# A change to a kernel

A Trainium2 kernel in Tile for eight cores. Each change is traced through the code before it is run; then its result is given, and at the end why.

## The inputs

From the reference program:

~~~python
D_MODEL = 2048
BATCH = 1
SEQ = 256
DEPTH = 1
ATT_HEAD_DIM = 64
ATT_Q_HEADS = 16
ATT_KV_HEADS = 4
ATT_GROUP = ATT_Q_HEADS // ATT_KV_HEADS
WINDOW = 128
ATT_BLOCK = WINDOW
ATT_WIDTH = ATT_Q_HEADS * ATT_HEAD_DIM
KV_WIDTH = ATT_KV_HEADS * ATT_HEAD_DIM
POOL_WINDOWS = (2, 4, 8, 16)
POOL_GROUPS = len(POOL_WINDOWS)
POOL_WIDTH = D_MODEL // 2
POOL_GROUP_DIM = POOL_WIDTH // POOL_GROUPS
D_INNER = D_MODEL
SSM_HEAD_DIM = 64
SSM_HEADS = D_INNER // SSM_HEAD_DIM
SSM_GROUPS = 4
HEADS_PER_GROUP = SSM_HEADS // SSM_GROUPS
D_STATE = 128
CONV_K = 4
CHUNK = 128
CONV_CH = D_INNER + 2 * SSM_GROUPS * D_STATE
N_BRANCH = 3
D_FF = -(-8 * D_MODEL // (3 * 256)) * 256
EPS = 1e-6
IN_WIDTHS = (ATT_WIDTH, KV_WIDTH, KV_WIDTH, POOL_WIDTH, D_INNER, CONV_CH, SSM_HEADS, N_BRANCH * D_MODEL)
IN_COLS = sum(IN_WIDTHS)
kernel_name = 'hybrid_gated_swa_pool_ssd_block'
_drawn_inputs = setup_float32
def setup_float32(seed: int = 0) -> dict:
    key = jax.random.key(0)
    ks = jax.random.split(key, 24)
    f32 = jnp.float32
    def nrm(k, shape, scale):
        return jax.random.normal(k, shape, f32) * scale
    dt0 = jnp.exp(jax.random.uniform(ks[6], (DEPTH, SSM_HEADS), f32, np.log(1e-3), np.log(1e-1)))
    dt_bias = dt0 + jnp.log(-jnp.expm1(-dt0))
    a_log = jnp.log(jax.random.uniform(ks[7], (DEPTH, SSM_HEADS), f32, 1.0, 16.0))
    return {
        'x': nrm(ks[0], (BATCH, SEQ, D_MODEL), 1.0),
        'ln1_w': 1.0 + nrm(ks[1], (DEPTH, D_MODEL), 0.05),
        'w_in': nrm(ks[2], (DEPTH, D_MODEL, IN_COLS), D_MODEL ** -0.5),
        'attn_sink': nrm(ks[3], (DEPTH, ATT_Q_HEADS), 0.5),
        'conv_w': nrm(ks[4], (DEPTH, CONV_K, CONV_CH), CONV_K ** -0.5),
        'conv_b': nrm(ks[5], (DEPTH, CONV_CH), 0.02),
        'dt_bias': dt_bias,
        'a_log': a_log,
        'd_skip': 1.0 + nrm(ks[8], (DEPTH, SSM_HEADS), 0.1),
        'ssm_norm_w': 1.0 + nrm(ks[9], (DEPTH, D_INNER), 0.05),
        'pool_w': nrm(ks[10], (DEPTH, POOL_GROUPS, POOL_GROUP_DIM, POOL_GROUP_DIM), POOL_GROUP_DIM ** -0.5),
        'pool_scale': 1.0 + nrm(ks[11], (DEPTH, POOL_WIDTH), 0.1),
        'w_attn_br': nrm(ks[12], (DEPTH, ATT_WIDTH, D_MODEL), ATT_WIDTH ** -0.5),
        'w_pool_br': nrm(ks[13], (DEPTH, POOL_WIDTH, D_MODEL), POOL_WIDTH ** -0.5),
        'w_ssm_br': nrm(ks[14], (DEPTH, D_INNER, D_MODEL), D_INNER ** -0.5),
        'w_out': nrm(ks[15], (DEPTH, D_MODEL, D_MODEL), D_MODEL ** -0.5),
        'ln2_w': 1.0 + nrm(ks[16], (DEPTH, D_MODEL), 0.05),
        'w_gate_up': nrm(ks[17], (DEPTH, D_MODEL, 2 * D_FF), D_MODEL ** -0.5),
        'w_down': nrm(ks[18], (DEPTH, D_FF, D_MODEL), D_FF ** -0.5),
        'final_w': 1.0 + nrm(ks[19], (D_MODEL,), 0.05),
    }
def setup_float32(seed=0):
    import zlib
    import numpy as np
    out = dict(_drawn_inputs(seed))
    spreads = {}
    factors = {'attn_sink': 8.0, 'conv_b': 4.188}
    for name, (base, spread) in spreads.items():
        noise = np.random.default_rng([zlib.crc32(name.encode()), seed]).standard_normal(out[name].shape)
        drawn = base * np.exp(spread * noise) if base else spread * noise
        out[name] = __import__('jax').numpy.asarray(drawn.astype(out[name].dtype))
    for name, factor in factors.items():
        out[name] = (out[name] * factor).astype(out[name].dtype)
    return out
def setup_inputs():
    return {k: jnp.asarray(v).astype(jnp.bfloat16) for k, v in setup_float32(0).items()}
~~~

## The kernel

This version passes the check below. Parts that the changes do not touch are left out, as marked.

~~~python
import numpy as np
import ml_dtypes
from concourse import mybir
import concourse.bass as bass
from concourse.replica_groups import PhysicalAddress, get_dma_mask_from_physical, logical_to_physical_core_id
ALL = ("core_a", "core_b", "hbm")
P = 128
BF = mybir.dt.bfloat16
F32 = mybir.dt.float32
ACTF = mybir.ActivationFunctionType
OP = mybir.AluOpType
EPS = 1e-6
NEG = -1e30
def input_shard_spec():
    return {
        "w_attn_br": (None, None, ALL),
        "w_pool_br": (None, None, ALL),
        "w_ssm_br": (None, None, ALL),
        "w_out": (None, None, ALL),
        "w_down": (None, None, ALL),
        "ln2_w": (None, ALL),
        "ssm_norm_w": (None, ALL),
# ... lines 23 to 31 left out
    ident = (i == j).astype(np.float32)
    tri = (i <= j).astype(np.float32)
# ... lines 34 to 42 left out
def kernel(tc, ins, outs):
    nc = tc.nc
    T = nc.tensor
    V = nc.vector
    A = nc.scalar
    G = nc.gpsimd
    S = nc.sync
# ... lines 50 to 53 left out
    pid = nc.sync.partition_id()
    pidg = nc.gpsimd.partition_id()
    pidv = nc.vector.partition_id()
    ds = bass.ds
# ... lines 58 to 63 left out
    ):
        def ps(shape=(P, 512), dt=F32, tag="ps"):
            return pp.tile(list(shape), dt, name=tag, tag=tag, bufs=5 if tag == "ps" else 3)
        def wtile(name, cols, tag=None, k=16):
            return wp.tile([P, k, cols], BF, name=name, tag=tag or name)
        cst = cp.tile([P, 8 * P], BF, name="cst")
        ident = cst[:, 0:128]
        tri = cst[:, 128:256]
        lst = cst[:, 256:384]
        mask_s = cst[:, 384:512]
        amask = cst[:, 512:896]
        ones = cst[:, 896:1024]
        A.dma_start(out=cst[:, 0:256], in_=ctab[:, :])
        vr1 = cp.tile([16, P], BF, name="vr1")
        G.dma_start(out=vr1[:], in_=ins["ln1_w"][0].rearrange("(k p) -> k p", p=P))
        sqd = cp.tile([P, 2], F32, name="sqd")
        V.memset(sqd[:, 0:1], 1.0)
        V.memset(ones, 1.0)
        epsc = cp.tile([P, 1], F32, name="epsc")
        V.memset(epsc[:], EPS)
        eps4 = cp.tile([P, 1], F32, name="eps4")
        V.memset(eps4[:], 4 * EPS)
        A.activation(sqd[:, 1:2], sqd[:, 0:1], ACTF.Sqrt)
        zw = cp.tile([P, 256], BF, name="zw", tag="fw")
        V.memset(zw[:], 0.0)
        pairv = pidv // 2
        zs = cp.tile([P, 2], BF, name="zs")
        V.tensor_copy(zs[:], zw[:, ds(pairv * 2, 2)])
        pwm = ps((P, 256), tag="pj")
        def warm(n):
            for i in range(n):
                T.matmul(pwm[:], ones, zw[:], start=True, stop=True)
        warm(11)
        x_sb = kp.tile([P, 2, 2048], BF, name="x_sb", tag="big", bufs=1)
# ... lines 98 to 100 left out
        par = pid % 2
        def load(dst, src, pieces):
            n = src.shape[1] // pieces
            for i in range(pieces):
                S.dma_start(out=dst[:, i * n:(i + 1) * n, :], in_=src[:, i * n:(i + 1) * n, :])
        def load_x(c):
            S.dma_start(out=x_sb[:, :, c * 512:(c + 1) * 512], in_=xr_[:, :, c * 512:(c + 1) * 512])
        w_xs = wtile("w_xs", 256, "s0")
        def load_xs(c):
            S.dma_start(out=w_xs[:, 4 * c:4 * c + 4, :], in_=win[:, 4 * c:4 * c + 4, ds(pid * 256 + 4608, 256)])
# ... lines 111 to 124 left out
        def load_g(br):
            load(w_g[br], win[:, :, ds(pid * 256 + (7712 + br * 2048), 256)], 4)
# ... lines 127 to 132 left out
        w_q = wtile("w_q", 128)
        load(w_q, win[:, :, ds(pid * 128, 128)], 4)
        load_g(2)
        pw = cp.tile([P, 2, 128], BF, name="pw")
        S.dma_start(out=pw[:], in_=ins["pool_w"][0][ds(pair, 1), :, ds(par * 128, 128)].rearrange("o (h p) d -> p (o h) d", p=P))
        hj = cp.tile([P, 8], BF, name="hj")
        holds = {}
        for nm in ("w_pb", "w_s1"):
            holds[nm] = wtile("hold_" + nm, 256, nm, 8)
            G.memset(holds[nm][:, 0, 0:1], 0.0)
        wgu_ = ins["w_gate_up"][0].rearrange("(k p) c -> p k c", p=P)
        nhalf = cp.tile([P, 8], F32, name="nhalf")
        G.memset(nhalf[:], -0.5)
        vra = cp.tile([15, P], BF, name="vra")
        vrb = cp.tile([5, P], BF, name="vrb")
# ... lines 148 to 151 left out
        for jj in range(2):
            G.dma_start(out=vra[4 * jj:4 * jj + 4, :], in_=cw[:, ds(pidg * 256 + 128 * jj, 128)])
        G.dma_start(out=vra[12:14, :], in_=cb_[0, ds(pidg * 256, 256)].rearrange("(j p) -> j p", p=P))
        G.dma_start(out=vra[8:12, :], in_=cw[:, ds(bcg_off, 128)])
        G.dma_start(out=vra[14:15, :], in_=cb_[:, ds(bcg_off, 128)])
        smalls = cp.tile([P, 14], BF, name="smalls")
        G.dma_start(out=smalls[:, 0:4], in_=ins["dt_bias"][0].partition_broadcast(P))
        G.dma_start(out=smalls[:, 4:8], in_=ins["a_log"][0].partition_broadcast(P))
        G.dma_start(out=smalls[:, 8:12], in_=ins["d_skip"][0].partition_broadcast(P))
        G.dma_start(out=smalls[:, 12:14], in_=ins["attn_sink"][0].partition_broadcast(P))
        G.dma_start(out=vrb[0:2, :], in_=ins["ssm_norm_w"][0].rearrange("(j p) -> j p", p=P))
        G.dma_start(out=vrb[2:4, :], in_=ins["ln2_w"][0].rearrange("(j p) -> j p", p=P))
        G.dma_start(out=vrb[4:5, :], in_=ins["pool_scale"][:, ds(pidg * 128, 128)])
        band = cp.tile([P, 384], BF, name="band")
        G.dma_start(out=band[:], in_=btab[ds(pairg, 1), :, :].rearrange("o p c -> (o p) c"))
        xr = kp.tile([P, 3, 260], BF, name="xr")
        G.memset(xr[:, :, 0:3], 0.0)
        pwd = cp.tile([P, 1], F32, name="pwd")
        G.tensor_tensor(pwd[:], nhalf[:, 1:2], nhalf[:, 0:1], OP.pow)
        G.tensor_scalar(lst, tri, -1.0, 1.0, OP.mult, OP.add)
        G.tensor_scalar(mask_s, lst, NEG, None, OP.mult)
        G.tensor_tensor(cst[:, 640:768], tri, ident, OP.subtract)
        G.tensor_scalar(cst[:, 512:640], cst[:, 640:768], NEG, None, OP.mult)
        G.tensor_scalar(cst[:, 640:768], cst[:, 640:768], -NEG, NEG, OP.mult, OP.add)
        G.tensor_copy(cst[:, 768:896], cst[:, 512:640])
        def gbuf(name, shape, dt=BF):
            return cp.tile(shape, dt, name=name, tag=name)
        hT = cp.tile([P, 16, 256], BF, name="hT", tag="hT")
        BC = gbuf("BC", [P, 2, 256])
        ap_g = gbuf("ap_g", [P, 2, 8, 256])
        attg = ap_g[:, 0]
        ppl = gbuf("ppl", [P, 2, 256])
        kvx = gbuf("kvx", [P, 2, 128])
        ymg = ap_g[:, 1]
        ssmg = gbuf("ssmg", [P, 8, 512])
        mrgg = gbuf("mrgg", [P, 2, 8, 2, 128])
        h2g = gbuf("h2g", [P, 2, 8, 2, 128])
        ssqg = gbuf("ssqg", [P, 8, 2], F32)
        sq2g = gbuf("sq2g", [P, 8, 2], F32)
        sq3g = gbuf("sq3g", [P, 2, 8], F32)
        shared = [BC[:], attg, ppl[:], kvx[:], ymg, ssmg[:], ssqg[:], *[g[:, th].rearrange("p r j t -> p r (j t)") for g in (mrgg, h2g) for th in range(2)], sq2g[:]]
        AGP = "R p f -> S p R f"
        with tc.collective(replica_groups=[list(range(8))], shared_outs=shared, sems=len(shared)) as cc:
            free_sems = list(cc.sems)
            def gather(dst, src):
                s = free_sems.pop(0)
                inc = cc.remote_dma_broadcast_einops(dst, src, remote_sem=s, repeat=AGP)
                cc.wait_inc(s, inc, acquire=[dst])
            def pair_exchange(dst, src):
                s = free_sems.pop(0)
                n = 0
                for arm in tc.SwitchCoreId([mybir.EngineType.Pool], n=128):
                    rank = arm.logical % 8
                    me = int(arm) % 128
                    n = 0
                    for r in (rank ^ 1, rank):
                        to = logical_to_physical_core_id(arm.logical - rank + r, arm.node_id_4)
                        pa = PhysicalAddress.from_phys(to, node_id=arm.node_id_4)
                        mask = get_dma_mask_from_physical(me, to)
                        n += mask.bit_count()
                        cc.remote_dma(dst[:, rank % 2], src, remote_sem=s, pid=pa.pnc, routing_id=pa.rid, dma_engine_mask=mask)
                cc.wait_inc(s, n, acquire=[dst])
            ss1 = kp.tile([P, 2, 4], F32, name="ss1")
            ln1c = cp.tile([P, 16], F32, name="ln1c")
            pxs = ps((P, 2, 256), tag="pj")
            def pair_mm(p, wt, k0, k1):
                for k in range(k0, k1):
                    for j in range(2):
                        T.matmul(p[:, j, :], wt[:, k, j * 128:(j + 1) * 128], hT[:, k, :], start=(k == 0 and j == 0), stop=(k == 15 and j == 1))
            def stats(c):
                cs = slice(c * 512, (c + 1) * 512)
                junka = kp.tile([P, 512], BF, name="junka", tag="j1")
                A.activation(junka[:], x_sb[:, 0, cs], ACTF.Square, accum_out=ss1[:, 0, c:c + 1])
                junkv = kp.tile([P, 512], BF, name="junkv", tag="j2")
                V.scalar_tensor_tensor(junkv[:], x_sb[:, 1, cs], 1.0, x_sb[:, 1, cs], OP.mult, OP.mult,
                                       accum_out=ss1[:, 1, c:c + 1])
            pts = {}
            def transp(c):
                pts[c] = [ps((P, 2, 256), BF) for _ in range(2)]
                for kk in range(4):
                    for b in range(2):
                        k = c * 4 + kk
                        T.transpose(pts[c][kk // 2][:, kk % 2, b * 128:(b + 1) * 128], x_sb[:, b, k * 128:(k + 1) * 128], ident)
            def evac(c):
                V.tensor_tensor(hT[:, c * 4:c * 4 + 2, :], pts[c][0][:], ln1c[:, c * 4:c * 4 + 2].unsqueeze(2).to_broadcast([P, 2, 256]), OP.mult)
                for kk in range(2, 4):
                    k = c * 4 + kk
                    A.activation(hT[:, k, :], pts[c][1][:, kk - 2, :], ACTF.Copy, scale=ln1c[:, k:k + 1])
            pv = ps((P, 64), BF, tag="pj")
# ... lines 241 to 257 left out
            def diag_rows(name, r, n):
                hi = kp.tile([P, n, 128], BF, name=name + "h", tag="dgh")
                lo = kp.tile([P, n, 128], BF, name=name + "l", tag="dgl")
                for b in range(n):
                    V.tensor_scalar(hi[:, b, :], ident, r[:, b:b + 1], None, OP.mult)
                    V.scalar_tensor_tensor(lo[:, b, :], ident, r[:, b:b + 1], hi[:, b, :], OP.mult, OP.subtract)
                return hi, lo
            def bcast_rows(hi, lo):
                p = ps((P, 256))
                T.matmul(p[:], ones, hi[:], start=True, stop=False)
                T.matmul(p[:], ones, lo[:], start=False, stop=True)
                return p
            ms = kp.tile([P, 2], F32, name="ms")
            V.tensor_reduce(ms[:], ss1[:], mybir.AxisListType.X, OP.add)
            sd = kp.tile([P, 2], F32, name="sd")
            A.activation(sd[:], ms[:], ACTF.Sqrt, bias=epsc[:], scale=1.0 / 2048)
            rstd1 = kp.tile([P, 2], F32, name="rstd1")
# ... lines 275 to 278 left out
            pz = ps((P, 2, 256), tag="pj")
            pair_mm(pz, w_z, 0, 4)
            prb = bcast_rows(dh, dl)
            r1B = kp.tile([P, 256], F32, name="r1B")
# ... lines 283 to 285 left out
            vca = cp.tile([P, 16], F32, name="vca")
            V.tensor_copy(vca[:, 0:15], pva[:, 0:15])
            hv = cp.tile([P, 16], F32, name="hv")
            V.tensor_scalar(hv[:, 0:15], vca[:, 0:15], 0.5, None, OP.mult)
            def r1x(n):
                return r1B[:].unsqueeze(1).to_broadcast([P, n, 256])
            V.tensor_tensor(xr[:, 0:2, 3:259], pxs[:], r1x(2), OP.mult)
            def proj(wt, c0=0, m=128):
                p = ps((P, 256), tag="pj")
                for k in range(16):
                    T.matmul(p[0:m, :], wt[:, k, c0:c0 + m], hT[:, k, :], start=(k == 0), stop=(k == 15))
                return p
            xcT = kp.tile([P, 3, 256], BF, name="xcT")
            def conv(i, E):
                acc = kp.tile([P, 256], F32, name="acc", tag=f"acc{i}")
                E.tensor_scalar(acc[:], xr[:, i, 0:256], hv[:, 4 * i:4 * i + 1], hv[:, 12 + i:13 + i], OP.mult, OP.add)
                for kk in range(1, 4):
                    E.scalar_tensor_tensor(acc[:], xr[:, i, kk:kk + 256], hv[:, 4 * i + kk:4 * i + kk + 1], acc[:], OP.mult, OP.add)
                th = kp.tile([P, 256], BF, name="thc", bufs=2)
                A.activation(th[:], acc[:], ACTF.Tanh)
                E.scalar_tensor_tensor(xcT[:, i, :], th[:], 1.0, acc[:], OP.add, OP.mult)
            conv(0, V)
            zp = kp.tile([P, 2, 256], F32, name="zp")
            V.tensor_tensor(zp[:], pz[:], r1x(2), OP.mult)
            thz = kp.tile([P, 2, 256], BF, name="thz")
            A.activation(thz[:], zp[:], ACTF.Tanh, scale=0.5)
            conv(1, V)
            zz = kp.tile([P, 2, 256], F32, name="zz", tag="f2z")
# ... lines 314 to 318 left out
            gate = cp.tile([P, 3, 2, 256], BF, name="gate")
            def gate_pair(br):
                pg = ps((P, 2, 256), tag="pj")
                pair_mm(pg, w_g[br], 0, 16)
                gp = kp.tile([P, 2, 256], F32, name="gp2", tag="zp")
                V.tensor_tensor(gp[:], pg[:], r1x(2), OP.mult)
                A.activation(gate[:, br], gp[:], ACTF.Tanh, scale=0.5)
            gate_pair(0)
            gate_pair(1)
            A.preload_act_table_set("natural_log_exp_and_others")
            pvb = ps((P, 64), BF)
            T.transpose(pvb[:, 0:5], vrb[:], ident[0:5, 0:5])
            vcb = cp.tile([P, 12], F32, name="vcb")
            V.tensor_copy(vcb[:, 0:5], pvb[:, 0:5])
            dcol = cp.tile([P, 2], F32, name="dcol")
            V.tensor_copy(dcol[0:64, :], smalls[0:64, 8:12:2])
            V.tensor_copy(dcol[64:128, :], smalls[64:128, 9:12:2])
            nsk = cp.tile([P, 2, 2], F32, name="nsk")
            V.tensor_scalar(nsk[:], smalls[:, 12:14].unsqueeze(2).to_broadcast([P, 2, 2]), -1.0, None, OP.mult)
            aexp = cp.tile([P, 4], F32, name="aexp")
            A.activation(aexp[:], smalls[:, 4:8], ACTF.Exp)
            xsl = cp.tile([P, 2, 256], BF, name="xsl")
            V.tensor_copy(xsl[:], x_sb[:, :, ds(pidv * 256, 256)])
            id2 = cp.tile([P, P], BF, name="id2")
            V.tensor_scalar(id2[:], ident, 2.0, None, OP.mult)
            kvm = kp.tile([P, 2, 64], BF, name="kvm")
            u_sb = kp.tile([P, 2, 128], BF, name="u_sb")
            dtr = kp.tile([P, 2, 4], F32, name="dtr")
            pf = [ps((P, 196), tag="pj") for _ in range(2)]
            for c in range(4):
                for b in range(2):
                    for k in range(4 * c, 4 * c + 4):
                        T.matmul(pf[b][:], hT[:, k, b * 128:(b + 1) * 128], w_f2[:, k, :], start=(k == 0), stop=(k == 15))
            px = ps((P, 2, 256), BF)
            for b in range(2):
                for j in range(2):
                    T.transpose(px[:, b, j * 128:(j + 1) * 128], xcT[:, j, b * 128:(b + 1) * 128], ident)
            pb = ps((P, 128), BF)
            T.transpose(pb[:], BC[:, 0, 0:128], ident)
            pcb = ps((P, 2, 128))
            for b in range(2):
                T.matmul(pcb[:, b, :], BC[:, 0, b * 128:(b + 1) * 128], BC[:, 1, b * 128:(b + 1) * 128], start=True, stop=True)
            for b in range(2):
                V.scalar_tensor_tensor(dtr[:, b, :], pf[b][:, 192:196], rstd1[:, b:b + 1], smalls[:, 0:4], OP.mult, OP.add)
            ab = kp.tile([P, 8], F32, name="ab")
            dtf = dtr[:].rearrange("p b h -> p (b h)")
            V.scalar_tensor_tensor(ab[:], dtf, -1.0, dtf, OP.mult, OP.max)
            ex = kp.tile([P, 8], F32, name="ex")
            A.activation(ex[:], ab[:], ACTF.Exp, scale=-1.0)
            lg = kp.tile([P, 8], F32, name="lg")
            A.activation(lg[:], ex[:], ACTF.Ln, bias=1.0)
            for b in range(2):
                V.tensor_scalar(kvm[:, b, :], pf[b][:, 0:64], rstd1[:, b:b + 1], None, OP.mult)
            pair_exchange(kvx[:], kvm[:].rearrange("p b c -> p (b c)"))
            for b in range(2):
                A.activation(u_sb[:, b, :], pf[b][:, 64:192], ACTF.Copy, scale=rstd1[:, b:b + 1])
            dt_ = kp.tile([P, 2, 4], F32, name="dt_")
            V.scalar_tensor_tensor(dt_[:].rearrange("p b h -> p (b h)"), dtf, 0.0, lg[:], OP.max, OP.add)
            dta = kp.tile([P, 2, 4], BF, name="dta")
            for b in range(2):
                V.scalar_tensor_tensor(dta[:, b, :], dt_[:, b, :], -1.0, aexp[:], OP.mult, OP.mult)
            R = []
            for b, E in ((0, V), (1, G)):
                r = kp.tile([P, 4, 128], BF, name=f"R{b}", tag=f"R{b}")
                E.tensor_tensor(r[:], tri.unsqueeze(1).to_broadcast([P, 4, 128]), dta[:, b, :].unsqueeze(2).to_broadcast([P, 4, 128]), OP.mult)
                R.append(r)
            cbs = kp.tile([P, 2, 128], BF, name="cbs")
            V.tensor_copy(cbs[:], pcb[:])
            b_nat = kp.tile([P, 128], BF, name="b_nat")
            A.copy(b_nat[:], pb[:])
            pq = ps((P, 256), tag="pj")
            def q_mm(k0, k1):
                for k in range(k0, k1):
                    T.matmul(pq[:], w_q[:, k, :], hT[:, k, :], start=(k == 0), stop=(k == 15))
            q_mm(0, 8)
            pm = ps()
            T.matmul(pm[:, 0:256], u_sb[:, 0, :], band[:, 0:256], start=True, stop=False)
            T.matmul(pm[:, 128:256], u_sb[:, 1, :], band[:, 256:384], start=False, stop=True)
            mixT = kp.tile([P, 256], BF, name="mixT")
            A.copy(mixT[:], pm[:, 0:256])
            A.copy(hj[:, 4:5], holds["w_pb"][:, 0, 0:1])
            w_pb = wtile("w_pb", 256, k=8)
            load(w_pb, ins["w_pool_br"][0].rearrange("(k p) c -> p k c", p=P), 2)
            w_ab = wtile("w_ab", 256, k=8)
            load(w_ab, ins["w_attn_br"][0].rearrange("(k p) c -> p k c", p=P), 2)
            wsv = ins["w_ssm_br"][0].rearrange("(k p) c -> p k c", p=P)
            w_s0 = wtile("w_s0", 256, k=8)
            load(w_s0, wsv[:, 0:8, :], 2)
            pair_exchange(ppl[:], mixT[:])
            xdt = kp.tile([P, 2, 4, 64], BF, name="xdt")
            for b in range(2):
                V.tensor_tensor(xdt[:, b], px[:, b, :].rearrange("p (h c) -> p h c", c=64),
                                dt_[:, b, :].unsqueeze(2).to_broadcast([P, 4, 64]), OP.mult)
            q_mm(8, 16)
            qT = kp.tile([P, 256], BF, name="qT")
            V.scalar_tensor_tensor(qT[:], pq[:], 0.125, r1B[:], OP.mult, OP.mult)
            pde = ps((P, 4))
            T.matmul(pde[:], lst, dta[:, 0, :], start=True, stop=True)
            dte = kp.tile([P, 4], F32, name="dte")
            A.activation(dte[:], pde[:], ACTF.Exp)
            D = []
            for b in range(2):
                pse = ps((P, 4, 128))
                T.matmul(pse[:], lst, R[b][:], start=True, stop=False)
                T.matmul(pse[:], ident, mask_s.unsqueeze(1).to_broadcast([P, 4, 128]), start=False, stop=True)
                dec = kp.tile([P, 4, 128], BF, name=f"dec{b}")
                A.activation(dec[:], pse[:], ACTF.Exp)
                D.append(dec)
            pac = ps((P, 4, 128))
            T.matmul(pac[:], ones, R[1][:], start=True, stop=True)
            eac = kp.tile([P, 4, 128], BF, name="eac")
            pkt = ps((P, 256), BF)
            for h in range(2):
                for b in range(2):
                    T.transpose(pkt[h * 64:h * 64 + 64, b * 128:(b + 1) * 128], kvx[:, 1, b * 64:(b + 1) * 64], ident)
            kT = kp.tile([P, 256], BF, name="kT")
            A.copy(kT[:], pkt[:])
            A.activation(eac[:], pac[:], ACTF.Exp)
            xw = kp.tile([P, 4, 64], BF, name="xw")
            V.tensor_tensor(xw[:], xdt[:, 0], dte[:].unsqueeze(2).to_broadcast([P, 4, 64]), OP.mult)
            M = []
            for b in range(2):
                m = kp.tile([P, 4, 128], BF, name=f"M{b}", tag=f"R{b}")
                V.tensor_tensor(m[:], D[b][:], cbs[:, b, :].unsqueeze(1).to_broadcast([P, 4, 128]), OP.mult)
                M.append(m)
            cts = kp.tile([P, 4, 128], BF, name="cts")
            V.tensor_tensor(cts[:], eac[:], BC[:, 1, 128:256].unsqueeze(1).to_broadcast([P, 4, 128]), OP.mult)
            pst = ps((P, 256))
            T.matmul(pst[:], b_nat[:], xw[:].rearrange("p h c -> p (h c)"), start=True, stop=True)
            prev = kp.tile([P, 256], BF, name="prev")
            A.copy(prev[:], pst[:])
            psc = []
            for h in range(2):
                p = ps()
                T.matmul(p[:, 0:384], ident, amask, start=True, stop=False)
                hs = slice(h * 64, h * 64 + 64)
                T.matmul(p[:, 0:128], qT[hs, 0:128], kT[hs, 0:128], start=False, stop=False)
                T.matmul(p[:, 128:384], qT[hs, 128:256], kT[hs, 0:256], start=False, stop=True)
                psc.append(p)
            py = ps((P, 2, 256))
            for j in range(2):
                for b in range(2):
                    for hh_ in range(2):
# ... lines 462 to 464 left out
                        if b == 1:
                            T.matmul(o, prev[:, h * 64:(h + 1) * 64], cts[:, h, :], start=False, stop=True)
            def g2_mm(p, j, k0, k1):
                for k in range(k0, k1):
                    T.matmul(p[:], w_g[2][:, k, j * 128:(j + 1) * 128], hT[:, k, :], start=(k == 0), stop=(k == 15))
# ... lines 470 to 472 left out
            ym = kp.tile([P, 256], BF, name="ym")
            A.activation(ym[:], pym[:], ACTF.Copy, scale=vcb[:, 4:5])
            gather(ymg, ym[:])
            pg0 = ps((P, 256), tag="pj")
            g2_mm(pg0, 0, 0, 16)
            mx = kp.tile([P, 2, 2], F32, name="mx")
            sk = kp.tile([P, 2, 2], F32, name="sk")
            den = kp.tile([P, 2, 2], F32, name="den")
            nmx = kp.tile([P, 2, 2], F32, name="nmx")
            pr = kp.tile([P, 2, 384], BF, name="pr")
# ... lines 483 to 491 left out
            esk = kp.tile([P, 2, 2], F32, name="esk")
            A.activation(esk[:], sk[:], ACTF.Exp)
            ys = kp.tile([P, 2, 256], F32, name="ys", tag="f1y")
            gT = kp.tile([P, 2, 256], BF, name="gT")
            gn = kp.tile([P, 2, 256], BF, name="gn")
# ... lines 497 to 502 left out
            sqt = kp.tile([P, 2, 256], BF, name="sqt")
            A.activation(sqt[:], gT[:], ACTF.Square)
            V.tensor_tensor(den[:], den[:], esk[:], OP.add)
            rin = kp.tile([P, 2, 2], F32, name="rin")
            V.reciprocal(rin[:], den[:])
            pr2 = kp.tile([P, 2, 384], BF, name="pr2")
            for h in range(2):
                V.tensor_scalar(pr2[:, h, 0:128], pr[:, h, 0:128], rin[:, h, 0:1], None, OP.mult)
                V.tensor_scalar(pr2[:, h, 128:384], pr[:, h, 128:384], rin[:, h, 1:2], None, OP.mult)
            pg1 = ps((P, 256), tag="pj")
            g2_mm(pg1, 1, 0, 8)
            psq = ps((P, 2))
# ... lines 515 to 517 left out
            ssq = kp.tile([P, 2], F32, name="ssq")
            A.copy(ssq[:], psq[:])
            gather(ssqg[:], ssq[:])
            ppt = ps((P, 6, 128), BF)
            for h in range(2):
                for c in range(3):
                    T.transpose(ppt[:, h * 3 + c, :], pr2[:, h, c * 128:(c + 1) * 128], ident)
            pT = kp.tile([P, 6, 128], BF, name="pT")
            V.tensor_copy(pT[:], ppt[:])
            g2_mm(pg1, 1, 8, 16)
            pat = ps((P, 256))
            for h in range(2):
                o = slice(h * 64, h * 64 + 64)
                T.matmul(pat[o, 0:128], kvx[:, 0, 0:64], pT[:, 3 * h, :], start=True, stop=True)
                T.matmul(pat[o, 128:256], kvx[:, 0, 0:64], pT[:, 3 * h + 1, :], start=True, stop=False)
                T.matmul(pat[o, 128:256], kvx[:, 0, 64:128], pT[:, 3 * h + 2, :], start=False, stop=True)
            attT = kp.tile([P, 256], BF, name="attT")
            A.copy(attT[:], pat[:])
            gather(attg, attT[:])
            A.copy(hj[:, 5:6], holds["w_s1"][:, 0, 0:1])
            w_s1 = wtile("w_s1", 256, k=8)
            load(w_s1, wsv[:, 8:16, :], 2)
            w_o = wtile("w_o", 256, "s0")
            load(w_o, ins["w_out"][0].rearrange("(k p) c -> p k c", p=P), 4)
            g01 = wtile("g01", 256, "f2", 8)
            load(g01, wgu_[:, 0:8, ds(pid * 704, 256)], 2)
            mA = kp.tile([P, 2, 256], F32, name="mA", tag="f1y")
            mB = kp.tile([P, 2, 256], F32, name="mB", tag="f2z")
            def branch(w, rhs):
                p = ps((P, 2, 256))
                for j in range(2):
                    for r in range(8):
                        T.matmul(p[:, j, :], w[:, r, j * 128:(j + 1) * 128], rhs[:, r, :], start=(r == 0), stop=(r == 7))
                return p
            p = branch(w_pb, ymg)
            gps = []
            for pgx in (pg0, pg1):
                gp = kp.tile([P, 256], F32, name="gp", bufs=2)
                V.tensor_tensor(gp[:], pgx[:], r1B[:], OP.mult)
                gps.append(gp)
            gs = kp.tile([P, 4, 2], F32, name="gs")
            V.tensor_tensor(gs[:], ssqg[:, 0::2, :], ssqg[:, 1::2, :], OP.add)
            lgs = kp.tile([P, 8], F32, name="lgs")
            A.activation(lgs[:], gs[:].rearrange("p g b -> p (g b)"), ACTF.Ln, bias=eps4[:], scale=1.0 / 512)
            grs = kp.tile([P, 8], F32, name="grs")
            A.activation(grs[:], lgs[:], ACTF.Exp, scale=-0.5)
            rB = kp.tile([P, 4, 256], BF, name="rB")
            dgs = []
            for g2 in range(2):
                dg = kp.tile([P, 4, 128], BF, name="dg", bufs=2)
                for q in range(4):
                    V.tensor_scalar(dg[:, q, :], ident, grs[:, g2 * 4 + q:g2 * 4 + q + 1], None, OP.mult)
                dgs.append(dg)
            for g2 in range(2):
                prb = ps((P, 4, 128))
                T.matmul(prb[:], ones, dgs[g2][:], start=True, stop=True)
                A.copy(rB[:, 2 * g2:2 * g2 + 2, :], prb[:].rearrange("p (g b) t -> p g (b t)", b=2))
            for j in range(2):
                A.activation(gate[:, 2, j, :], gps[j][:], ACTF.Tanh, scale=0.5)
            V.scalar_tensor_tensor(mA[:], gate[:, 1], 1.0, p[:], OP.add, OP.mult)
            p = branch(w_ab, attg)
            po = [ps((P, 2, 128), tag="pj") for _ in range(2)]
            for th in range(2):
                for j in range(2):
                    T.matmul(po[th][:, j, :], xsl[:, th, j * 128:(j + 1) * 128], id2[:], start=(j == 0), stop=False)
            ssn = kp.tile([P, 16, 256], BF, name="ssn", tag="big", bufs=1)
            ssv = ssmg[:].rearrange("p r (j t) -> p (r j) t", j=2)
            for g in range(4):
                V.tensor_tensor(ssn[:, 4 * g:4 * g + 4, :], ssv[:, 4 * g:4 * g + 4, :], rB[:, g, :].unsqueeze(1).to_broadcast([P, 4, 256]), OP.mult)
            V.scalar_tensor_tensor(mB[:], gate[:, 0], 1.0, p[:], OP.add, OP.mult)
            V.tensor_tensor(mA[:], mA[:], mB[:], OP.add)
            mT = kp.tile([P, 2, 2, 128], BF, name="mT")
            for th in range(2):
                ts = slice(th * 128, th * 128 + 128)
                p = ps((P, 2, 128))
                for j in range(2):
                    for r in range(16):
                        T.matmul(p[:, j, :], (w_s0 if r < 8 else w_s1)[:, r % 8, j * 128:(j + 1) * 128], ssn[:, r, ts], start=(r == 0), stop=(r == 15))
                V.scalar_tensor_tensor(mB[:, :, ts], gate[:, 2, :, ts], 1.0, p[:], OP.add, OP.mult)
                V.tensor_tensor(mT[:, th], mA[:, :, ts], mB[:, :, ts], OP.add)
                if th == 0:
                    V.tensor_tensor(hj[:, 3:4], mT[:, 0, 0, 0:1], w_q[:, 0, 0:1], OP.mult)
                    g01b = wtile("g01b", 256, "w_q", 8)
                    load(g01b, wgu_[:, 8:16, ds(pid * 704, 256)], 2)
                gather(mrgg[:, th].rearrange("p r j t -> p r (j t)"), mT[:, th].rearrange("p j t -> p (j t)"))
            hold1 = wtile("hold1", 256, "u01", 8)
            V.memset(hold1[:, 0, 0:1], 0.0)
            V.tensor_tensor(hj[:, 0:1], mT[:, 1, 0, 0:1], hold1[:, 0, 0:1], OP.mult)
            u01a = wtile("u01a", 256, "u01", 8)
            load(u01a, wgu_[:, 0:8, ds(pid * 704 + 5632, 256)], 2)
            h2 = kp.tile([P, 2, 2, 128], BF, name="h2")
            x2 = kp.tile([P, 2, 2, 128], BF, name="x2")
            sq2 = kp.tile([P, 2, 2, 128], BF, name="sq2")
            ln2b = vcb[:, 2:4].unsqueeze(2).to_broadcast([P, 2, 128])
            for th in range(2):
                for j in range(2):
                    for k in range(16):
                        T.matmul(po[th][:, j, :], w_o[:, k, j * 128:(j + 1) * 128], mrgg[:, th, k // 2, k % 2, :], start=False, stop=(j == 1 and k == 15))
                V.tensor_tensor(h2[:, th], po[th][:], ln2b, OP.mult)
                gather(h2g[:, th].rearrange("p r j t -> p r (j t)"), h2[:, th].rearrange("p j t -> p (j t)"))
                A.activation(sq2[:, th], po[th][:], ACTF.Square)
                A.activation(x2[:, th], po[th][:], ACTF.Copy, scale=0.5)
            hold3 = wtile("hold3", 256, "u01b", 8)
            V.memset(hold3[:, 0, 0:1], 0.0)
            V.tensor_tensor(hj[:, 1:2], h2[:, 1, 0, 0:1], hold3[:, 0, 0:1], OP.mult)
            u01b = wtile("u01b", 256, "u01b", 8)
            load(u01b, wgu_[:, 8:16, ds(pid * 704 + 5632, 256)], 2)
            psq2 = ps((P, 2))
            for b in range(2):
                for j in range(2):
                    T.matmul(psq2[:, b:b + 1], sq2[:, b, j, :], ones[:, 0:1], start=(j == 0), stop=(j == 1))
            ssq2 = kp.tile([P, 2], F32, name="ssq2")
            V.tensor_copy(ssq2[:], psq2[:])
            gather(sq2g[:], ssq2[:])
            gru = wtile("gru", 1024, "L")
            load(gru[:, :, 0:448], wgu_[:, :, ds(pid * 704 + 256, 448)], 8)
            load(gru[:, :, 512:960], wgu_[:, :, ds(pid * 704 + 5632 + 256, 448)], 8)
            gr = gru[:, :, 0:512]
            ur = gru[:, :, 512:1024]
            wd = ins["w_down"][0].rearrange("(r q) c -> q r c", r=8)
            dn01 = wtile("dn01", 256, "s0")
            dn = [dn01[:, 0:8], dn01[:, 8:16], None, None, None]
            load(dn[0], wd[0:128, :, :], 2)
            load(dn[1], wd[128:256, :, :], 2)
            def load_dn(f, tag, gate_ap):
                V.tensor_tensor(hj[:, 2 + f:3 + f], gate_ap, dn_old[tag][:, 0, 0:1], OP.mult)
                dn[f] = wtile(f"dn{f}", 256, tag, k=8)
                load(dn[f], wd[f * 128:(f + 1) * 128, :, :], 2)
            dn_old = {"w_s0": w_s0, "w_s1": w_s1, "w_pb": w_pb}
            x3t = kp.tile([P, 2, 8, 256], BF, name="x3t", tag="big", bufs=1)
            G.memset(x3t[:], 0.0)
            G.memset(sq3g[:], 0.0)
            def gproj(wt, c0):
                p = ps((P, 256), tag="pj")
                for k in range(16):
                    w = wt[k // 8][:, k % 8, c0:c0 + 128] if isinstance(wt, tuple) else wt[:, k, c0:c0 + 128]
                    T.matmul(p[:].rearrange("p (h t) -> p h t", h=2), w, h2g[:, :, k // 2, k % 2, :], start=(k == 0), stop=(k == 15))
                return p
            pgs = [ps((P, 256)) for _ in range(2)]
            for th in range(2):
                for f in range(2):
                    for k in range(16):
                        T.matmul(pgs[f][:, th * 128:th * 128 + 128], (g01 if k < 8 else g01b)[:, k % 8, f * 128:f * 128 + 128], h2g[:, th, k // 2, k % 2, :], start=(k == 0), stop=(k == 15))
            r2a = kp.tile([P, 2], F32, name="r2a")
            V.tensor_reduce(r2a[:], sq2g[:].rearrange("p r b -> p b r"), mybir.AxisListType.X, OP.add)
            V.tensor_scalar(r2a[:], r2a[:], 1.0 / 2048, 4 * EPS, OP.mult, OP.add)
            r2 = kp.tile([P, 2], F32, name="r2")
            G.tensor_tensor(r2[:], r2a[:], nhalf[:, 0:2], OP.pow)
            dh, dl = diag_rows("d2", r2, 2)
            pu0 = gproj((u01a, u01b), 0)
            prb = bcast_rows(dh, dl)
            r2B = kp.tile([P, 256], F32, name="r2B")
            A.copy(r2B[:], prb[:])
            r2H = kp.tile([P, 256], F32, name="r2H")
            A.activation(r2H[:], prb[:], ACTF.Copy, scale=0.5)
            actg = []
            for i, t in enumerate(("ap_g", "hT", "ssmg")):
                at = cp.tile([P, 2, 8, 256], BF, name=f"act{i}", tag=t)
# ... lines 676 to 678 left out
        with tc.collective(replica_groups=[list(range(8))], shared_outs=shared2, sems=len(shared2) + 1, stream="ffn") as cc:
            free_sems = list(cc.sems)
            def gate_act(pg, n):
                gs_ = kp.tile([P, 256], BF, name="gs_", bufs=3)
                V.tensor_tensor(gs_[0:n, :], pg, r2B[0:n, :], OP.mult)
                th = kp.tile([P, 256], BF, name="thf", bufs=2)
                A.activation(th[0:n, :], gs_[0:n, :], ACTF.Tanh, scale=0.5)
                a1 = kp.tile([P, 256], BF, name="a1", bufs=4)
                V.scalar_tensor_tensor(a1[0:n, :], th[0:n, :], 1.0, gs_[0:n, :], OP.add, OP.mult)
                return a1
            def up_act(a1, pu, n, ft):
                us = kp.tile([P, 256], BF, name="us", bufs=3)
                V.tensor_tensor(us[0:n, :], pu, r2H[0:n, :], OP.mult)
                ac = kp.tile([P, 256], BF, name="ac", bufs=4)
                V.tensor_tensor(ac[0:n, :], a1[0:n, :], us[0:n, :], OP.mult)
                gather(actg[ft][0:n], ac[0:n, :])
                return ac
            a1s = [gate_act(pgs[f][:], 128) for f in range(2)]
            up_act(a1s[0], pu0[:], 128, 0)
            up_act(a1s[1], gproj((u01a, u01b), 128)[:], 128, 1)
            a1s = []
            for f in range(3):
                pg = gproj(gr, f * 128)
                a1s.append(gate_act(pg[:], 128))
            G.tensor_copy(gru[:, :, 448:512], gru[:, :, 896:960])
            ac = up_act(a1s[0], gproj(ur, 0)[:], 128, 2)
            load_dn(2, "w_s0", ac[:, 0:1])
            load_dn(3, "w_s1", ac[:, 1:2])
            p5 = gproj(gr, 384)
            a1 = gate_act(p5[0:64, :], 64)
            up_act(a1, p5[64:128, :], 64, 5)
            for f in range(1, 3):
                pu = gproj(ur, f * 128)
                ac = up_act(a1s[f], pu[:], 128, 2 + f)
                if f == 1:
                    V.tensor_tensor(hj[:, 7:8], ac[:, 0:1], w_bc[:, 0, 0:1], OP.mult)
                    dn5 = wtile("dn5", 256, "w_bc", k=4)
                    S.dma_start(out=dn5[0:64], in_=wd[640:704, 0::2, :])
                    S.dma_start(out=dn5[64:128], in_=wd[640:704, 1::2, :])
                    load_dn(4, "w_pb", ac[:, 0:1])
            S.dma_start(out=actg[5][64:128, 0::2, :], in_=actg[5][0:64, 1::2, :])
            fw = cp.tile([P, 256], BF, name="fw", tag="fw")
# ... lines 721 to 723 left out
            for b in range(2):
                for j in range(2):
                    T.matmul(pd[b][:, j * 128:(j + 1) * 128], x2[:, b, j, :], ident, start=(j == 0), stop=False)
            outv = out[0].rearrange("(b p) d -> b p d", p=P)
            ot2 = cp.tile([P, 2, 2048], BF, name="ot2", tag="mrgg")
# ... lines 729 to 743 left out
            def finish(b):
                t3 = kp.tile([P, 1], F32, name="t3", bufs=2)
                V.tensor_reduce(t3[:], sq3g[:, b, :], mybir.AxisListType.X, OP.add)
                s3 = kp.tile([P, 1], F32, name="s3f", bufs=2)
                A.activation(s3[:], t3[:], ACTF.Sqrt, bias=epsc[:], scale=1.0 / 2048)
                r3 = kp.tile([P, 1], F32, name="r3", bufs=2)
# ... lines 750 to 755 left out
                A.dma_start(out=outv[b][:, 1536:2048], in_=ot2[:, b, 1536:2048])
            def down(b, f, last=False):
                bs = slice(b * 128, (b + 1) * 128)
                if f == 5:
                    for q in range(4):
                        T.matmul(pd[b][:], actg[5][:, 2 * q, bs], dn5[:, q, :], start=False, stop=False)
                else:
                    for r in range(8):
                        T.matmul(pd[b][:], actg[f][:, r, bs], dn[f][:, r, :], start=False, stop=(last and r == 7))
# ... lines 765 to 767 left out
            for b in range(2):
                down(b, 5)
                down(b, 4, True)
                y3 = kp.tile([P, 256], BF, name="y3", bufs=2)
                V.tensor_tensor(y3[:], pd[b][:], fw[:], OP.mult)
                s3 = kp.tile([P, 1], F32, name="s3", bufs=2)
                junk = kp.tile([P, 256], BF, name="junk3", bufs=2)
# ... lines 775 to 779 left out
~~~

## The check

Each version is built for the chip and then run in the instruction-level simulator with its race detector on. The run must end, and the outputs must be finite and agree with the reference within bounds. A version can fail by a data race, a semaphore race, a deadlock, NaN or inf, wrong values, a read of memory that it has not written, or a refusal by the build. The simulator fills memory that was never written with NaN and refuses most reads of bytes that still belong to an earlier tile. Tile gives a tile its slot at its first write; tiles of one tag take their slots in the order in which the code first writes them, while other ready work may be reordered; a deadlock over slots is found when the kernel is built.

## Change 1, to the kernel above

~~~diff
--- before.py
+++ after.py
@@ -169,7 +169,6 @@
         pwd = cp.tile([P, 1], F32, name="pwd")
         G.tensor_tensor(pwd[:], nhalf[:, 1:2], nhalf[:, 0:1], OP.pow)
         G.tensor_scalar(lst, tri, -1.0, 1.0, OP.mult, OP.add)
-        G.tensor_scalar(mask_s, lst, NEG, None, OP.mult)
         G.tensor_tensor(cst[:, 640:768], tri, ident, OP.subtract)
         G.tensor_scalar(cst[:, 512:640], cst[:, 640:768], NEG, None, OP.mult)
         G.tensor_scalar(cst[:, 640:768], cst[:, 640:768], -NEG, NEG, OP.mult, OP.add)
@@ -353,6 +352,9 @@
             for b in range(2):
                 for j in range(2):
                     T.transpose(px[:, b, j * 128:(j + 1) * 128], xcT[:, j, b * 128:(b + 1) * 128], ident)
+            pm = ps()
+            T.matmul(pm[:, 0:256], u_sb[:, 0, :], band[:, 0:256], start=True, stop=False)
+            T.matmul(pm[:, 128:256], u_sb[:, 1, :], band[:, 256:384], start=False, stop=True)
             pb = ps((P, 128), BF)
             T.transpose(pb[:], BC[:, 0, 0:128], ident)
             pcb = ps((P, 2, 128))
@@ -363,6 +365,8 @@
             ab = kp.tile([P, 8], F32, name="ab")
             dtf = dtr[:].rearrange("p b h -> p (b h)")
             V.scalar_tensor_tensor(ab[:], dtf, -1.0, dtf, OP.mult, OP.max)
+            for b in range(2):
+                A.activation(u_sb[:, b, :], pf[b][:, 64:192], ACTF.Copy, scale=rstd1[:, b:b + 1])
             ex = kp.tile([P, 8], F32, name="ex")
             A.activation(ex[:], ab[:], ACTF.Exp, scale=-1.0)
             lg = kp.tile([P, 8], F32, name="lg")
@@ -370,30 +374,11 @@
             for b in range(2):
                 V.tensor_scalar(kvm[:, b, :], pf[b][:, 0:64], rstd1[:, b:b + 1], None, OP.mult)
             pair_exchange(kvx[:], kvm[:].rearrange("p b c -> p (b c)"))
-            for b in range(2):
-                A.activation(u_sb[:, b, :], pf[b][:, 64:192], ACTF.Copy, scale=rstd1[:, b:b + 1])
             dt_ = kp.tile([P, 2, 4], F32, name="dt_")
             V.scalar_tensor_tensor(dt_[:].rearrange("p b h -> p (b h)"), dtf, 0.0, lg[:], OP.max, OP.add)
             dta = kp.tile([P, 2, 4], BF, name="dta")
             for b in range(2):
                 V.scalar_tensor_tensor(dta[:, b, :], dt_[:, b, :], -1.0, aexp[:], OP.mult, OP.mult)
-            R = []
-            for b, E in ((0, V), (1, G)):
-                r = kp.tile([P, 4, 128], BF, name=f"R{b}", tag=f"R{b}")
-                E.tensor_tensor(r[:], tri.unsqueeze(1).to_broadcast([P, 4, 128]), dta[:, b, :].unsqueeze(2).to_broadcast([P, 4, 128]), OP.mult)
-                R.append(r)
-            cbs = kp.tile([P, 2, 128], BF, name="cbs")
-            V.tensor_copy(cbs[:], pcb[:])
-            b_nat = kp.tile([P, 128], BF, name="b_nat")
-            A.copy(b_nat[:], pb[:])
-            pq = ps((P, 256), tag="pj")
-            def q_mm(k0, k1):
-                for k in range(k0, k1):
-                    T.matmul(pq[:], w_q[:, k, :], hT[:, k, :], start=(k == 0), stop=(k == 15))
-            q_mm(0, 8)
-            pm = ps()
-            T.matmul(pm[:, 0:256], u_sb[:, 0, :], band[:, 0:256], start=True, stop=False)
-            T.matmul(pm[:, 128:256], u_sb[:, 1, :], band[:, 256:384], start=False, stop=True)
             mixT = kp.tile([P, 256], BF, name="mixT")
             A.copy(mixT[:], pm[:, 0:256])
             A.copy(hj[:, 4:5], holds["w_pb"][:, 0, 0:1])
@@ -405,6 +390,20 @@
             w_s0 = wtile("w_s0", 256, k=8)
             load(w_s0, wsv[:, 0:8, :], 2)
             pair_exchange(ppl[:], mixT[:])
+            R = []
+            for b, E in ((0, V), (1, G)):
+                r = kp.tile([P, 4, 128], BF, name=f"R{b}", tag=f"R{b}")
+                E.tensor_tensor(r[:], tri.unsqueeze(1).to_broadcast([P, 4, 128]), dta[:, b, :].unsqueeze(2).to_broadcast([P, 4, 128]), OP.mult)
+                R.append(r)
+            cbs = kp.tile([P, 2, 128], BF, name="cbs")
+            V.tensor_tensor(cbs[:], pcb[:], tri.unsqueeze(1).to_broadcast([P, 2, 128]), OP.mult)
+            b_nat = kp.tile([P, 128], BF, name="b_nat")
+            A.copy(b_nat[:], pb[:])
+            pq = ps((P, 256), tag="pj")
+            def q_mm(k0, k1):
+                for k in range(k0, k1):
+                    T.matmul(pq[:], w_q[:, k, :], hT[:, k, :], start=(k == 0), stop=(k == 15))
+            q_mm(0, 8)
             xdt = kp.tile([P, 2, 4, 64], BF, name="xdt")
             for b in range(2):
                 V.tensor_tensor(xdt[:, b], px[:, b, :].rearrange("p (h c) -> p h c", c=64),
@@ -419,8 +418,7 @@
             D = []
             for b in range(2):
                 pse = ps((P, 4, 128))
-                T.matmul(pse[:], lst, R[b][:], start=True, stop=False)
-                T.matmul(pse[:], ident, mask_s.unsqueeze(1).to_broadcast([P, 4, 128]), start=False, stop=True)
+                T.matmul(pse[:], lst, R[b][:], start=True, stop=True)
                 dec = kp.tile([P, 4, 128], BF, name=f"dec{b}")
                 A.activation(dec[:], pse[:], ACTF.Exp)
                 D.append(dec)
@@ -543,13 +541,14 @@
             load(g01, wgu_[:, 0:8, ds(pid * 704, 256)], 2)
             mA = kp.tile([P, 2, 256], F32, name="mA", tag="f1y")
             mB = kp.tile([P, 2, 256], F32, name="mB", tag="f2z")
-            def branch(w, rhs):
-                p = ps((P, 2, 256))
+            def branch(w, rhs, ts):
+                n = ts.stop - ts.start
+                p = ps((P, 2, n))
                 for j in range(2):
                     for r in range(8):
-                        T.matmul(p[:, j, :], w[:, r, j * 128:(j + 1) * 128], rhs[:, r, :], start=(r == 0), stop=(r == 7))
+                        T.matmul(p[:, j, :], w[:, r, j * 128:(j + 1) * 128], rhs[:, r, ts], start=(r == 0), stop=(r == 7))
                 return p
-            p = branch(w_pb, ymg)
+            p = branch(w_pb, ymg, slice(0, 256))
             gps = []
             for pgx in (pg0, pg1):
                 gp = kp.tile([P, 256], F32, name="gp", bufs=2)
@@ -575,20 +574,23 @@
             for j in range(2):
                 A.activation(gate[:, 2, j, :], gps[j][:], ACTF.Tanh, scale=0.5)
             V.scalar_tensor_tensor(mA[:], gate[:, 1], 1.0, p[:], OP.add, OP.mult)
-            p = branch(w_ab, attg)
             po = [ps((P, 2, 128), tag="pj") for _ in range(2)]
             for th in range(2):
                 for j in range(2):
                     T.matmul(po[th][:, j, :], xsl[:, th, j * 128:(j + 1) * 128], id2[:], start=(j == 0), stop=False)
             ssn = kp.tile([P, 16, 256], BF, name="ssn", tag="big", bufs=1)
             ssv = ssmg[:].rearrange("p r (j t) -> p (r j) t", j=2)
-            for g in range(4):
+            def ssn_mul():
+              for g in range(4):
                 V.tensor_tensor(ssn[:, 4 * g:4 * g + 4, :], ssv[:, 4 * g:4 * g + 4, :], rB[:, g, :].unsqueeze(1).to_broadcast([P, 4, 256]), OP.mult)
-            V.scalar_tensor_tensor(mB[:], gate[:, 0], 1.0, p[:], OP.add, OP.mult)
-            V.tensor_tensor(mA[:], mA[:], mB[:], OP.add)
             mT = kp.tile([P, 2, 2, 128], BF, name="mT")
             for th in range(2):
                 ts = slice(th * 128, th * 128 + 128)
+                p = branch(w_ab, attg, ts)
+                if th == 0:
+                    ssn_mul()
+                V.scalar_tensor_tensor(mB[:, :, ts], gate[:, 0, :, ts], 1.0, p[:], OP.add, OP.mult)
+                V.tensor_tensor(mA[:, :, ts], mA[:, :, ts], mB[:, :, ts], OP.add)
                 p = ps((P, 2, 128))
                 for j in range(2):
                     for r in range(16):
@@ -615,13 +617,14 @@
                         T.matmul(po[th][:, j, :], w_o[:, k, j * 128:(j + 1) * 128], mrgg[:, th, k // 2, k % 2, :], start=False, stop=(j == 1 and k == 15))
                 V.tensor_tensor(h2[:, th], po[th][:], ln2b, OP.mult)
                 gather(h2g[:, th].rearrange("p r j t -> p r (j t)"), h2[:, th].rearrange("p j t -> p (j t)"))
+                if th == 0:
+                    hold3 = wtile("hold3", 256, "u01b", 8)
+                    V.memset(hold3[:, 0, 0:1], 0.0)
+                    V.tensor_tensor(hj[:, 1:2], h2[:, 0, 0, 0:1], hold3[:, 0, 0:1], OP.mult)
+                    u01b = wtile("u01b", 256, "u01b", 8)
+                    load(u01b, wgu_[:, 8:16, ds(pid * 704 + 5632, 256)], 2)
                 A.activation(sq2[:, th], po[th][:], ACTF.Square)
                 A.activation(x2[:, th], po[th][:], ACTF.Copy, scale=0.5)
-            hold3 = wtile("hold3", 256, "u01b", 8)
-            V.memset(hold3[:, 0, 0:1], 0.0)
-            V.tensor_tensor(hj[:, 1:2], h2[:, 1, 0, 0:1], hold3[:, 0, 0:1], OP.mult)
-            u01b = wtile("u01b", 256, "u01b", 8)
-            load(u01b, wgu_[:, 8:16, ds(pid * 704 + 5632, 256)], 2)
             psq2 = ps((P, 2))
             for b in range(2):
                 for j in range(2):
@@ -653,18 +656,19 @@
                     w = wt[k // 8][:, k % 8, c0:c0 + 128] if isinstance(wt, tuple) else wt[:, k, c0:c0 + 128]
                     T.matmul(p[:].rearrange("p (h t) -> p h t", h=2), w, h2g[:, :, k // 2, k % 2, :], start=(k == 0), stop=(k == 15))
                 return p
-            pgs = [ps((P, 256)) for _ in range(2)]
+            pgs = [ps((P, 256)) for _ in range(4)]
             for th in range(2):
-                for f in range(2):
+                for f in range(4):
                     for k in range(16):
-                        T.matmul(pgs[f][:, th * 128:th * 128 + 128], (g01 if k < 8 else g01b)[:, k % 8, f * 128:f * 128 + 128], h2g[:, th, k // 2, k % 2, :], start=(k == 0), stop=(k == 15))
+                        w = ((g01, g01b), (u01a, u01b))[f // 2][k // 8]
+                        T.matmul(pgs[f][:, th * 128:th * 128 + 128], w[:, k % 8, (f % 2) * 128:(f % 2) * 128 + 128],
+                                 h2g[:, th, k // 2, k % 2, :], start=(k == 0), stop=(k == 15))
             r2a = kp.tile([P, 2], F32, name="r2a")
             V.tensor_reduce(r2a[:], sq2g[:].rearrange("p r b -> p b r"), mybir.AxisListType.X, OP.add)
             V.tensor_scalar(r2a[:], r2a[:], 1.0 / 2048, 4 * EPS, OP.mult, OP.add)
             r2 = kp.tile([P, 2], F32, name="r2")
             G.tensor_tensor(r2[:], r2a[:], nhalf[:, 0:2], OP.pow)
             dh, dl = diag_rows("d2", r2, 2)
-            pu0 = gproj((u01a, u01b), 0)
             prb = bcast_rows(dh, dl)
             r2B = kp.tile([P, 256], F32, name="r2B")
             A.copy(r2B[:], prb[:])
@@ -694,8 +698,8 @@
                 gather(actg[ft][0:n], ac[0:n, :])
                 return ac
             a1s = [gate_act(pgs[f][:], 128) for f in range(2)]
-            up_act(a1s[0], pu0[:], 128, 0)
-            up_act(a1s[1], gproj((u01a, u01b), 128)[:], 128, 1)
+            up_act(a1s[0], pgs[2][:], 128, 0)
+            up_act(a1s[1], pgs[3][:], 128, 1)
             a1s = []
             for f in range(3):
                 pg = gproj(gr, f * 128)
~~~

### Trace

1. The diff, hunk by hunk.
- Constants: the G write of `mask_s` (cst columns 384:512) is removed.
- After the `px` transposes: `pm = ps()` and its two matmuls now come here, reading `u_sb` and `band`.
- After `ab`: the two ACT copies that write `u_sb` from `pf[b][:, 64:192]` now stand here.
- After `pair_exchange(kvx...)`: the old `u_sb` copies, R, cbs, b_nat, `q_mm(0, 8)` and the old `pm` matmuls leave.
- After `pair_exchange(ppl...)`: R, cbs, b_nat and q_mm return, and cbs is now multiplied by `tri`.
- `pse`: one matmul with stop=True, no mask matmul.
- `branch`: takes `ts`, tile width n.
- Merge loop: the attention branch runs per half, and `ssn_mul` is called inside th 0.
- `hold3`/`u01b`: moved into th 0 of the output projection.
- `pgs`: four banks of tag ps instead of two, with `pu0` removed; `up_act` reads `pgs[2]` and `pgs[3]`.

2. `mask_s`. Its reader was `T.matmul(pse[:], ident, mask_s...)`, which is removed too. No other printed line names `mask_s`. The neighbouring G instruction still writes 640:768 from `tri` and `ident`, and `lst` is still written before its readers. This closes.

3. Is the causal mask still applied? `pse[s,t]` is the sum over k of lst[k,s]·R[k,t], with lst = 1 where k > s and R = dta[k] where k <= t. For s=5, t=3 no k satisfies both, so the sum is 0 and exp gives 1. For s=5, t=9 it is dta[6..9], as before. The product `M = D * cbs` then needs cbs to be zero at s > t. `pcb[s,t]` has s on partitions, and tri is `(i <= j)`, so at (5,3) tri is 0 and at (5,9) it is 1. The old mask sent exp to 0 at the same places. The values agree.

4. Is the new `V.tensor_tensor(cbs[:], pcb[:], tri...)` legal? It has one PSUM input and one SBUF input, and the output is in SBUF. The Trainium skill's PSUM page allows one PSUM tensor input for a VectorE instruction. The shape is [128,2,128] on each side. It closes.

5. The `pm` matmuls. The code reads in this order:
`T.transpose(px[:, b, ...], xcT...)`, four times;
`pm = ps()`;
`T.matmul(pm[:, 0:256], u_sb[:, 0, :], band[:, 0:256], start=True, stop=False)`;
`T.matmul(pm[:, 128:256], u_sb[:, 1, :], band[:, 256:384], start=False, stop=True)`.
Question: who has written `u_sb` by then? The tile is created as `u_sb = kp.tile([P, 2, 128], BF, name="u_sb")`, just before `pf`. Between that call and the `pm` matmuls stand `dtr`, the two `pf` tiles, the 32 `pf` matmuls and the `px` transposes. None writes `u_sb`, and no line is left out in that stretch.

6. The only writer is `A.activation(u_sb[:, b, :], pf[b][:, 64:192], ACTF.Copy, scale=rstd1[:, b:b + 1])`. It now stands after `pb`, `pcb`, the dtr operations and `ab`, still later than the matmuls. Its move upward past `ex`, `lg` and `kvm` does not reach above them. The name is bound once, so the matmuls mean this same tile.

7. Could the scheduler put the copies first? Tile records dependencies from the access history in the order the code traces. At the matmul trace, `u_sb` has no write, so there is no read-after-write edge to wait for. The later copies become writes after a read, ordered behind the matmuls. For b=0, the matmul reads 128 columns in 128 partitions of an unwritten tile; for b=1, the other 128. The tile takes its slot at its first write, so at the read it does not even own one. The bytes are unwritten or belong to an earlier tile. This holds on every schedule and on every core.

8. What would follow: `A.copy(mixT[:], pm[:, 0:256])` would take the result into `pair_exchange(ppl[:], mixT[:])`. NaN would be a consequence of the unwritten read, not a separate origin.

9. PSUM flags of `pm`: the first matmul clears the bank and writes 0:256, the second adds on 128:256. These are unchanged and close. Slots: px, pm, pb, pcb take four of five ps slots, and b_nat, cbs and mixT free three of them, so there is no cycle here.

10. `branch` by halves. For th 0, ts is 0:128 and p is [128,2,128] fp32, 1 KiB in a bank; for th 1, ts is 128:256. `mB[:, :, ts]` and `mA[:, :, ts]` cover disjoint halves, and mA was filled by the pool branch. `mB[:, :, ts]` is rewritten by the ssm product only after mA has consumed it, both on V with Tile's dependencies. The first call with `slice(0, 256)` gives n=256. `ssn_mul` runs in th 0 before the first `ssn` matmul. It closes.

11. `hold3` in th 0. `h2[:, 0]` is written by `V.tensor_tensor(h2[:, th]...)` just above, and `hold3[:, 0, 0:1]` by the memset. hold3 is released by V's multiply before `u01b` takes the slot. No printed line above `hold3` uses the tag u01b.

12. `pgs` with four tiles. Each holds 256 fp32, so one bank of tag ps each. With psq2 evacuated by `V.tensor_copy(ssq2...)`, four are live and `prb` is the fifth of five. `r2B` and `r2H` need only prb, so they are not starved. Within one bank th 0 finishes at k=15 before th 1 starts with start=True. That clears bits, not data, and the groups use columns 0:128 and 128:256. Index check: f=3, k=9 gives u01b, k%8=1, columns 128:256, matching the removed `gproj((u01a, u01b), 128)`. `pd` is allocated in lines left out, so its tag is not judged.

13. Weighing: the changes to the mask, the branch halves and the four-bank projection hold in the printed lines. The `pm` matmuls placed before the only writer of `u_sb` do not. That fault is certain and is met in the middle of the kernel, before any of the later hunks matter. The forecast is a read of memory never written, caught at the read or at the build's handling of a tile with no slot.

Verdict before the run: it reads memory that it has not written, or goes out of bounds (chance of passing: 2 in 100).

### Result

The version read memory that it had not written, or went out of bounds.

~~~text
concourse.bass_interp.WorkerFailure: Worker process crashed during simulation: 1 (exit code 1), 2 (exit code 1), 3 (exit code 1), 4 (exit code 1), 5 (exit code 1), 6 (exit code 1), 7 (exit code 1), 8 (exit code 1)
Worker 1 raised RuntimeError: Attempt to read data for sbuf tensor u_sb_799 (id: 79) accessed memory that's uninitialized
(The other workers' errors are in this exception's `raised`, and on stderr.)
~~~

## Trying a fix

Steps 5 to 7 found this fault: the uninitialized read of `u_sb_799` on workers 1 to 8 is the moved `pm` matmuls. The repair must write `u_sb` first; moving its copies above `pm` keeps both early, as they need only `pf` and `rstd1`.

~~~diff
--- before.py
+++ after.py
@@ -353,4 +353,6 @@
                 for j in range(2):
                     T.transpose(px[:, b, j * 128:(j + 1) * 128], xcT[:, j, b * 128:(b + 1) * 128], ident)
+            for b in range(2):
+                A.activation(u_sb[:, b, :], pf[b][:, 64:192], ACTF.Copy, scale=rstd1[:, b:b + 1])
             pm = ps()
             T.matmul(pm[:, 0:256], u_sb[:, 0, :], band[:, 0:256], start=True, stop=False)
@@ -366,6 +368,4 @@
             dtf = dtr[:].rearrange("p b h -> p (b h)")
             V.scalar_tensor_tensor(ab[:], dtf, -1.0, dtf, OP.mult, OP.max)
-            for b in range(2):
-                A.activation(u_sb[:, b, :], pf[b][:, 64:192], ACTF.Copy, scale=rstd1[:, b:b + 1])
             ex = kp.tile([P, 8], F32, name="ex")
             A.activation(ex[:], ab[:], ACTF.Exp, scale=-1.0)
~~~

Both halves of `u_sb` are now written before the `pm` matmuls are traced, so Tile makes the matmuls wait. The tag `ps` then holds `px`, `pm`, `pb` and `pcb`, four of five slots, and `mixT` frees `pm` without needing a later tile. The remaining risk is a fault that the crash hid, in the four `pgs` banks beside the left-out `pd`, or in the earlier `u01b`. Their printed order shows no cycle, so a pass is likely. Chance of passing: 86 in 100.

The patched version passed the check.

The run confirms that writing `u_sb` before the `pm` matmuls cures the fault, though the patched version was not run on a chip. The patch gives up no part of the change; the other hunks passed only together, so none is proven alone. Moving the `pm` matmuls below the copies was the other place to mend. The paragraph before the patch gives the read to "workers 1 to 8": the printed error names it for worker 1, and for the others only exit code 1.

## Why change 1 failed

The deciding rule comes from the language: dependencies follow the access history in the order the code traces, so a read waits only for writes traced before it. Before the change the `u_sb` copies stood above the `pm` matmuls and protected them.

A chip would be harmed (not run). The code fixes that the matmuls take whatever bytes lie there, and `mixT` carries the result through `pair_exchange(ppl[:], mixT[:])` into `ppl`.

The trace in hindsight. The forecast was right, and steps 5 to 7 decided it.

Step 2 is false in "No other printed line names `mask_s`": `mask_s = cst[:, 384:512]` still names it. No printed line reads it after the change, so the closure stands. Step 9 is loose in "the first matmul clears the bank": it clears the written bits of the bank and not its data, as step 12 says of `pgs`. Its conclusion stands.

Step 13 left open whether the build or the simulator would object. The result settles that the build gave a program and the simulator refused the read. The tag of `pd` (step 12) rested on left-out lines; the patched version keeps the four `pgs` tiles and passes. The runs showed no second fault.

To carry over. When a consumer is hoisted in a Tile kernel, check that every write whose value it must read still stands above it in the code. Moving the producer up part of the way leaves the read ordered before the write.
